# A change to a kernel

A Trainium2 kernel in raw Bass. Each change is traced through the code before it is run; then its result is given, and at the end why.

## The inputs

From the reference program:

~~~python
D_MODEL = 1024
BATCH = 1
SEQ = 1024
DEPTH = 1
D_MIX = D_MODEL
LRU_WIDTH = D_MIX // 2
LRU_BLOCKS = 8
LRU_BLOCK = LRU_WIDTH // LRU_BLOCKS
CONV_WIDTH = 4
LRU_C = 8.0
ATT_HEAD_DIM = 64
ATT_WIDTH = D_MIX - LRU_WIDTH
ATT_HEADS = ATT_WIDTH // (2 * ATT_HEAD_DIM)
ATT_V_DIM = 2 * ATT_HEAD_DIM
Q_BLOCK = 128
ROPE_THETA = 10000.0
D_FF = 4 * D_MODEL
NORM_EPS = 1e-6
IN_COLS = 2 * LRU_WIDTH + 3 * ATT_WIDTH
kernel_name = "hymba_style_rglru_diffattn_layer"
_drawn_inputs = setup_inputs
def setup_inputs(seed: int = 0) -> dict:
    key = jax.random.key(seed)
    ks = jax.random.split(key, 24)
    f32 = jnp.float32
    L = DEPTH
    def nrm(k, shape, scale):
        return jax.random.normal(k, shape, f32) * scale
    def gain(k, n):
        return 1.0 + 0.02 * jax.random.normal(k, (L, n), f32)
    u = jax.random.uniform(ks[10], (L, LRU_WIDTH), f32, 0.9, 0.999)
    a0 = u ** (1.0 / LRU_C)
    lru_lambda = jnp.log(a0) - jnp.log1p(-a0)
    return {
        "x": jax.random.normal(ks[0], (BATCH, SEQ, D_MODEL), f32),
        "norm_mix_pre": gain(ks[1], D_MODEL),
        "w_in": nrm(ks[2], (L, D_MODEL, IN_COLS), D_MODEL ** -0.5),
        "conv_w": nrm(ks[3], (L, CONV_WIDTH, LRU_WIDTH), CONV_WIDTH ** -0.5),
        "conv_b": nrm(ks[4], (L, LRU_WIDTH), 0.01),
        "w_gate_a": nrm(ks[5], (L, LRU_BLOCKS, LRU_BLOCK, LRU_BLOCK), LRU_BLOCK ** -0.5),
        "b_gate_a": nrm(ks[6], (L, LRU_WIDTH), 0.01),
        "w_gate_x": nrm(ks[7], (L, LRU_BLOCKS, LRU_BLOCK, LRU_BLOCK), LRU_BLOCK ** -0.5),
        "b_gate_x": nrm(ks[8], (L, LRU_WIDTH), 0.01),
        "lru_lambda": lru_lambda,
        "lambda_q1": nrm(ks[11], (L, ATT_HEAD_DIM), 0.1),
        "lambda_k1": nrm(ks[12], (L, ATT_HEAD_DIM), 0.1),
        "lambda_q2": nrm(ks[13], (L, ATT_HEAD_DIM), 0.1),
        "lambda_k2": nrm(ks[14], (L, ATT_HEAD_DIM), 0.1),
        "att_head_norm": gain(ks[15], ATT_V_DIM),
        "w_out": nrm(ks[16], (L, D_MIX, D_MODEL), D_MIX ** -0.5),
        "norm_mix_post": gain(ks[17], D_MODEL),
        "norm_mlp_pre": gain(ks[18], D_MODEL),
        "w_up": nrm(ks[19], (L, D_MODEL, D_FF), D_MODEL ** -0.5),
        "w_down": nrm(ks[20], (L, D_FF, D_MODEL), D_FF ** -0.5),
        "norm_mlp_post": gain(ks[21], D_MODEL),
    }
def setup_inputs(seed=0):
    import zlib
    import numpy as np
    out = dict(_drawn_inputs(seed))
    spreads = {}
    factors = {'b_gate_a': 64.0,
     'b_gate_x': 64.0,
     'att_head_norm': 4.179,
     'norm_mix_post': 10.267,
     'norm_mlp_pre': 40.568,
     'norm_mlp_post': 54.55,
     'conv_b': 5.164}
    for name, (base, spread) in spreads.items():
        noise = np.random.default_rng([zlib.crc32(name.encode()), seed]).standard_normal(out[name].shape)
        drawn = base * np.exp(spread * noise) if base else spread * noise
        out[name] = __import__('jax').numpy.asarray(drawn.astype(out[name].dtype))
    for name, factor in factors.items():
        out[name] = (out[name] * factor).astype(out[name].dtype)
    return out
~~~

## The kernel

This version passes the check below. Parts that the changes do not touch are left out, as marked.

~~~python
import math
from contextlib import ExitStack
import numpy as np
import concourse.bass as bass
from concourse import mybir
F32 = mybir.dt.float32
F32R = mybir.dt.float32r
ACT = mybir.ActivationFunctionType
ALU = mybir.AluOpType
AX = mybir.AxisListType
P = 128
D = 1024
T = 1024
KC = D // P
TT = T // P
HALF = 512
LRU = D // 2
LC = LRU // P
HEADS = 4
FF = 4 * D
TAPS = 4
EPS = 1e-6
LAM_INIT = 0.8 - 0.6 * math.exp(-0.3 * 0)
Q_SCALE = 64 ** -0.5
LRU_C = 8.0
GELU_A = 0.044715
GELU_S = 2.0 * math.sqrt(2.0 / math.pi)
MASKED = -1e30
N_LRU = 2 * LC
N_V = 4
N_QK = 2 * HEADS
N_OUT = 16
P_VA = N_LRU
P_VB = P_VA + N_V
P_QK = P_VB + N_V
P_OUT = P_QK + N_QK
P_UP = P_OUT + N_OUT
GROUPS = FF // (2 * P)
PIECES = P_UP + 4 * GROUPS
C_GPRE, C_GMLP = 0, KC
C_CONVW = 2 * KC
C_CONVB = C_CONVW + TAPS * LC
C_BA = C_CONVB + LC
C_BX = C_BA + LC
C_LAM = C_BX + LC
C_HEADG = C_LAM + LC
NCOLS = C_HEADG + 1
def build(nc, x, weights, gate_weights, columns, lam_rows, post_gains, rope, constants, out):
    with ExitStack() as ctx:
        ctx.enter_context(nc.allow_non_contiguous_dma(reason="small parameters"))
        base = (nc.sbuf_base + 63) // 64 * 64
        KB = 1024
        at_x = base
# ... lines 54 to 58 left out
        def sb(name, shape, dt, offset):
            return nc.alloc_sbuf_tensor_at(name, shape, dt, offset=offset)
        xh = sb("xh", [P, KC, T], F32R, at_x)
        xl = sb("xl", [P, KC, T], F32R, at_x + 32 * KB)
        yacc = [sb("yacc0", [P, 4, D], F32, at_x + 16 * KB), sb("yacc1", [P, 4, D], F32, at_x + 48 * KB)]
        x_b = yacc[0]
        hm_b = yacc[1]
        yh = sb("yh", [P, KC, T], F32R, at_y)
        yl = sb("yl", [P, KC, T], F32R, at_y + 32 * KB)
        u_t = sb("u_t", [P, LC, T], F32, at_y)
# ... lines 69 to 72 left out
        x_a = sb("x_a", [P, KC, T], F32, at_y)
        hm_a = sb("hm_a", [P, KC, T], F32, at_y + 32 * KB)
        x_sb = sb("x_sb", [P, TT, D], F32, at_v)
        v_t = sb("v_t", [P, TT, HALF], F32, at_v)
        h_sb = sb("h_sb", [P, TT, D], F32, at_v)
        raw = [sb(f"raw{s}", [P, D], F32, at_w + 4 * s * KB) for s in range(2)]
        wh = [sb(f"wh{s}", [P, D], F32R, at_w + (8 + 4 * s) * KB) for s in range(2)]
        wl = [sb(f"wl{s}", [P, D], F32R, at_w + (16 + 4 * s) * KB) for s in range(2)]
# ... lines 81 to 108 left out
        ident = small("ident", [P, P])
# ... lines 110 to 112 left out
        cols = small("cols", [P, NCOLS])
# ... lines 114 to 116 left out
        mean_sq = small("mean_sq", [P, 5, TT])
        var = small("var", [P, TT])
        root = small("root", [P, TT])
        t1 = small("t1", [P, TT])
        t2 = small("t2", [P, TT])
        rstd = small("rstd", [P, 4, TT])
# ... lines 123 to 136 left out
        pair = [ctx.enter_context(nc.psum_tensor(f"pair{j}", [P, 2 * HALF], F32)) for j in range(4)]
        def bank(b):
            return pair[b // 2][:, HALF * (b % 2):HALF * (b % 2) + HALF]
        def qk(n):
            return (u_t, xc_t)[n // 4][:, n % 4, :]
        def score_bank(s, m):
            b = HALF * (s % 2) if s % TT < 4 else 0
            return pair[m][:, b:]
        def sem(name):
            return ctx.enter_context(nc.semaphore(name))
# ... lines 147 to 150 left out
        raw_loaded = [sem(f"raw_loaded{s}") for s in range(2)]
        w_hi = sem("w_hi")
        w_lo = sem("w_lo")
        piece_used = sem("piece_used")
# ... lines 155 to 168 left out
        tr_done = sem("tr_done")
        tr_hi = sem("tr_hi")
        tr_lo = sem("tr_lo")
# ... lines 172 to 212 left out
        out_bank = sem("out_bank")
        y_copied = sem("y_copied")
        post_var = sem("post_var")
        post_root = sem("post_root")
        x_back = sem("x_back")
        y_scaled = sem("y_scaled")
        h_added = sem("h_added")
        g_post_loaded = sem("g_post_loaded")
        h_done = sem("h_done")
        h_squared = sem("h_squared")
        pre_var = sem("pre_var")
        pre_root = sem("pre_root")
        pre_rstd = sem("pre_rstd")
        hm_scaled = sem("hm_scaled")
        hm_scaled_v = sem("hm_scaled_v")
        acc_zero = sem("acc_zero")
        up_done = sem("up_done")
# ... lines 230 to 246 left out
        def mm3(pe, o, a_hi, a_lo, b_hi, b_lo, first, last):
            pe.matmul(o, a_hi, b_hi, start=first, stop=False)
            pe.matmul(o, a_hi, b_lo, start=False, stop=False)
            return pe.matmul(o, a_lo, b_hi, start=False, stop=last)
        def groups_upto(s):
            return sum(n % TT // 4 + 1 for n in range(s + 1))
        def last_pair(t):
            return (2 + t) % 4
# ... lines 255 to 257 left out
        UNITS = 2 * N_QK
        EARLY = 5
        steps = TT * HEADS
        def unit_bank(u):
            return bank(4 + u % 2 if u <= EARLY else 4)
        def unit_end(u):
            return 2 * (u - EARLY) + 1 if u > EARLY else 1
        MERGED = GROUPS - 2
        def used(p):
            def is_last(n):
                return (P_VA <= n < P_QK or n >= P_OUT) and (n - P_VA) % 4 == 3
            if P_QK <= p < P_OUT:
                return qk_bank, 2 * (p - P_QK) + 2
            quarters = sum(is_last(n) for n in range(p + 1))
            others = N_QK if p >= P_OUT else 0
            return (out_bank, 4 * quarters) if is_last(p) else (piece_used, p + 1 - quarters - others)
        def mixed_slot(k):
            return (k + LC) % KC
        def halves(ap):
            return ap.rearrange("p (a b) -> p a b", b=HALF)
        def tile_a(t_, t):
            return t_[:, 2 * t:2 * t + 2, HALF:T]
        def pieces_of(t):
            return t[:, :].rearrange("p (k c) -> p k c", c=P)
        @block.sync
        def _(sp):
# ... lines 284 to 304 left out
        def _(pool):
# ... lines 306 to 311 left out
            for c in range(LC):
                pool.wait_ge(mix_hi, c + 1)
                nc.gpsimd.tensor_tensor(xl[:, LC + c, :], gel[:, c, :], xh[:, LC + c, :].bitcast(F32),
                                        ALU.subtract).then_inc(lru_mixed, 1)
            pool.wait_ge(spread_done, 2 * HEADS)
            pool.dma_start(g_post[:, :], post_gains[0].partition_broadcast(P)).then_inc(g_post_loaded, 16)
            pool.wait_ge(mix_lo, HEADS)
            for t in range(TT // 2):
                pool.dma_start(tile_a(x_a, t), halves(x[0, P * t:P * t + P, :])).then_inc(x_back, 16)
            for half in range(2):
                if half == 1:
                    pool.wait_ge(out_bank, 3 * TT)
                    pool.dma_start(x_b[:, :, :], x[0, T // 2:T, :].rearrange("(t p) d -> p t d", p=P)
                                   ).then_inc(x_back, 16)
                for t in range(2):
                    pool.wait_ge(y_scaled, 4 * half + t + 1)
                    pool.wait_ge(x_back, 16 * (4 + half))
                    hv = halves(h_sb[:, 4 * half + t, :])
                    xv = halves(x_b[:, t, :]) if half else tile_a(x_a, t)
                    nc.gpsimd.tensor_tensor(hv, hv, xv, ALU.add).then_inc(h_added, 1)
            pool.wait_ge(h_done, 4)
            pool.wait_ge(h_added, 4)
            nc.gpsimd.memset(yacc[0][:, :, :], 0.0).then_inc(acc_zero, 1)
            pool.wait_ge(tr_done, 32)
            nc.gpsimd.memset(yacc[1][:, :, :], 0.0).then_inc(acc_zero, 1)
            for t in range(TT):
                d = slice(0, HALF) if t == TT - 1 else slice(0, D)
                pool.wait_ge(fin_scaled, t + 1)
                nc.gpsimd.tensor_tensor(h_sb[:, t, d], h_sb[:, t, d], yacc[t // 4][:, t % 4, d],
                                        ALU.add).then_inc(fin_done, 1)
        @block.tensor
        def _(pe):
            def transposes(tiles, b):
                for t in range(4):
                    mm = pe.transpose(bank(b)[:, P * t:P * t + P], tiles[t], ident[:, :])
                mm.then_inc(tr_done, 1)
            def feature_bank(slot, o, rh, rl, hf, split_from=None):
                tok = slice(HALF * hf, HALF * hf + HALF)
                for k in range(KC):
                    if split_from is not None:
                        pe.wait_ge(tr_lo, split_from + k + 1)
                    mm = mm3(pe, o, pieces_of(wh[slot])[:, k, :], pieces_of(wl[slot])[:, k, :],
                             rh[:, k, tok], rl[:, k, tok], k == 0, k == KC - 1)
                return mm
            def feature_piece(slot, out_pair, rh, rl):
                for hf in range(2):
                    yield feature_bank(slot, out_pair[:, HALF * hf:HALF * hf + HALF], rh, rl, hf)
            def token_piece(slot, j, tiles, bank0, copied=None, chunk=lambda k: k):
                for kk in range(2):
                    k = 2 * j + kk
                    w_cols = slice(HALF * kk, HALF * kk + HALF)
                    for n, t in enumerate(tiles):
                        tok = slice(P * t, P * t + P)
                        if k == 0 and copied is not None:
                            pe.wait_ge(copied[0], copied[1] + n + 1)
                        mm = mm3(pe, bank(bank0 + n), xh[:, chunk(k), tok], xl[:, chunk(k), tok], wh[slot][:, w_cols],
                                 wl[slot][:, w_cols], k == 0, k == KC - 1)
                        if k == KC - 1:
                            mm.then_inc(out_bank, 1)
                if j < KC // 2 - 1:
                    mm.then_inc(piece_used, 1)
# ... lines 373 to 505 left out
            def spread(h):
                pe.wait_ge(diag_done, h + 1)
                if h >= 2:
                    pe.wait_ge(o_norm, h - 1)
                for hf in range(2):
                    mm = pe.matmul(pair[2 + h % 2][:, HALF * hf:HALF * hf + HALF], ones[:, :],
                                   diag[:, h % 2, HALF * hf:HALF * hf + HALF], start=True, stop=True)
                    mm.then_inc(spread_done, 1)
            def hm_transposes(half, k):
                if half == 0:
                    tiles = [hm_a[:, 2 * t + k // 4, HALF + P * (k % 4):HALF + P * (k % 4) + P] for t in range(4)]
                else:
                    tiles = [hm_b[:, t, P * k:P * k + P] for t in range(4)]
                if k < 4:
                    pe.wait_ge(y_copied, 12 + 4 * half)
                else:
                    pe.wait_ge(tr_lo, 16 + 8 * half + k - 3)
                transposes(tiles, 4 * half + k % 4)
            for quarter in range(4):
                for j in range(4):
                    pe.wait_ge(w_lo, P_OUT + 4 * quarter + j + 1)
                    if quarter == 0:
                        if j < 2:
# ... lines 529 to 534 left out
                        if j == 2:
                            spread(2)
                            spread(3)
                    if quarter == 3 and j >= 2:
                        pe.wait_ge(hm_scaled, 4)
                        for k in range(4 * (j - 2), 4 * (j - 2) + 4):
                            hm_transposes(0, k)
                    token_piece(j % 2, j, range(4 * (quarter // 2), 4 * (quarter // 2) + 4), 4 * (quarter % 2),
                                (y_copied, 4 * quarter - 8) if quarter >= 2 else None, mixed_slot)
            def up(g2):
                for cc in range(2):
                    pe.wait_ge(w_lo, 2 * g2 + (P_UP - 2) + cc + 1)
                    for mm in feature_piece(cc, pair[cc], yh, yl):
                        mm.then_inc(up_done, 1)
            def up_waits(g2):
                pe.wait_ge(relu_done, 2 * g2)
            def down(g, par, wait_piece):
                pe.wait_ge(act_lo, 4 * g + 4)
                pe.wait_ge(w_lo, wait_piece)
                for t in range(TT):
                    if t >= 2 or not (isinstance(g, int) and g == 0):
                        pe.wait_ge(y_added, 8 * g + t - 1)
                    tok = slice(P * t, P * t + P)
                    for hf in range(2):
                        o = pair[2 + t % 2][:, HALF * hf:HALF * hf + HALF]
                        d = slice(HALF * hf, HALF * hf + HALF)
                        for cc in range(2):
                            a = 2 * par + cc
                            mm = mm3(pe, o, xh[:, a, tok], xl[:, a, tok], wdh[:, cc, d], wdl[:, cc, d], cc == 0,
                                     cc == 1)
                    mm.then_inc(down_done, 1)
# ... lines 566 to 596 left out
            for cc in range(2):
                pe.wait_ge(w_lo, P_UP + cc + 1)
                feature_bank(cc, bank(2 * cc), yh, yl, 0, 16).then_inc(up_done, 1)
            pe.wait_ge(hm_scaled, 6)
            pe.wait_ge(hm_scaled_v, 2)
            for k in range(KC):
                hm_transposes(1, k)
            for cc in range(2):
                feature_bank(cc, bank(2 * cc + 1), yh, yl, 1, 24).then_inc(up_done, 1)
            up_waits(2)
            up(2)
            down(0, 0, P_UP + 6)
# ... lines 609 to 622 left out
        def _(act):
            def hi(p, dst, slot_wait=None):
                s = slot_wait[2]
                act.wait_ge(raw_loaded[s], slot_wait[3])
                if slot_wait[0] is not None:
                    act.wait_ge(slot_wait[0], slot_wait[1])
                act.activation(dst, raw[s][:, :], ACT.Copy).then_inc(w_hi, 1)
            def hi_early(p):
                free = (None, None) if p < 2 else used(p - 2)
                hi(p, wh[p % 2][:, :], (*free, p % 2, 16 * (p // 2 + 1)))
# ... lines 633 to 649 left out
            def split_hi(n, dst, gain0, b):
                hf, k = divmod(n % 16, KC)
                act.wait_ge(tr_done, n + 1)
                act.activation(dst[:, k, HALF * hf:HALF * hf + HALF], bank(b), ACT.Copy,
                               scale=cols[:, gain0 + k:gain0 + k + 1]).then_inc(tr_hi, 1)
# ... lines 655 to 709 left out
            def v_copies(half):
                for t in range(4 * half, 4 * half + 4):
                    act.wait_ge(out_bank, t + 1)
                    act.activation(v_t[:, t, :], bank(t), ACT.Copy).then_inc(v_ready, 1)
# ... lines 714 to 787 left out
            for h in range(HEADS):
                if h % 2 == 0:
                    hi_early(P_OUT + 2 + h // 2)
                act.wait_ge(o_norm, h + 1)
                act.activation(xh[:, h, :], qk(2 * h), ACT.Copy).then_inc(mix_hi, 1)
            def roots(half, var_sem, root_sem):
                sl = slice(4 * half, 4 * half + 4)
                act.wait_ge(var_sem, half + 1)
                act.activation(root[:, sl], var[:, sl], ACT.Sqrt).then_inc(root_sem, 1)
            def copies(quarter):
                cols_ = slice(HALF * (quarter % 2), HALF * (quarter % 2) + HALF)
                for n in range(4):
                    t = 4 * (quarter // 2) + n
                    o = bank(4 * (quarter % 2) + n)
                    done = 4 * quarter + n
                    act.wait_ge(out_bank, TT + done + 1)
                    act.activation(h_sb[:, t, cols_], o, ACT.Copy)
                    if done >= 2:
                        act.wait_ge(y_copied, done - 1)
                    act.activation(junk[:, done % 2, 0:HALF], o, ACT.Square,
                                   accum_out=mean_sq[:, 4 if quarter % 2 else 1, t:t + 1]).then_inc(y_copied, 1)
            def h_squares(half, tiles):
                for t in tiles:
                    n = 4 * half + t
                    if t < 2:
                        act.wait_ge(h_added, 2 * half + t + 1)
                    else:
                        act.wait_ge(h_done, 2 * half + t - 1)
                    if n >= 2:
                        act.wait_ge(h_squared, n - 1)
                    act.wait_ge(y_copied, 8 * half + 8)
                    act.activation(junk[:, n % 2, :], h_sb[:, n, :], ACT.Square,
                                   accum_out=mean_sq[:, 2, n:n + 1]).then_inc(h_squared, 1)
            def hm_tiles(half):
                act.wait_ge(pre_rstd, half + 1)
                for t in range(2 if half else 4):
                    act.activation(halves(hm_b[:, t, :]) if half else tile_a(hm_a, t),
                                   halves(h_sb[:, 4 * half + t, :]), ACT.Copy,
                                   scale=rstd[:, 2, 4 * half + t:4 * half + t + 1]).then_inc(hm_scaled, 1)
            for quarter in range(2):
                p = P_OUT + 4 * quarter
                for j in range(4 if quarter == 0 else 2, 6):
                    hi_early(p + j)
# ... lines 831 to 833 left out
            roots(0, post_var, post_root)
            hi_early(p + 3)
            h_squares(0, (0, 1))
            hi_early(p + 4)
            h_squares(0, (2, 3))
            roots(0, pre_var, pre_root)
            hm_tiles(0)
            hi_early(p + 5)
            copies(2)
            p = P_OUT + 12
            hi_early(p + 2)
            for k in range(4):
                split_hi(16 + k, yh, C_GMLP, k)
            hi_early(p + 3)
            for k in range(4, KC):
                split_hi(16 + k, yh, C_GMLP, k % 4)
            hi_early(p + 4)
            copies(3)
            roots(1, post_var, post_root)
            hi_early(p + 5)
            h_squares(1, range(4))
            roots(1, pre_var, pre_root)
            hm_tiles(1)
            for k in range(KC):
                split_hi(24 + k, yh, C_GMLP, 4 + k % 4)
            def act_unit(g, par, cc, hf):
                first = isinstance(g, int) and g == 0
                n, slot = (2 * hf + cc, cc) if first else (4 * g + 2 * cc + hf, hf)
                act.wait_ge(up_done, n + 1)
                if not (first and hf == 0):
                    act.wait_ge(act_lo, n - 1)
                act.activation(relu[:, slot, :], bank(2 * cc + hf), ACT.Relu).then_inc(relu_done, 1)
                act.wait_ge(relu_done, n + 1)
                act.activation(xh[:, 2 * par + cc, HALF * hf:HALF * hf + HALF], relu[:, slot, :],
                               ACT.Square).then_inc(act_hi, 1)
# ... lines 869 to 875 left out
                    late = 2 if up_next else 0
                    w = (None, None) if isinstance(g, int) and g == 0 else (down_done, 8 * g)
                    hi(None, wdh[:, cc, :], (*w, cc, 32 * g + 16 * (P_UP // 2 + 2 + late // 2)))
            for hf in range(2):
                for cc in range(2):
                    act_unit(0, 0, cc, hf)
            act.wait_ge(h_squared, TT)
            for cc in range(2):
                hi(None, wh[cc][:, :], (up_done, 3 + cc, cc, 16 * (P_UP // 2 + 2)))
# ... lines 885 to 912 left out
        def _(dve):
            chain = [0]
            def link(ins):
                chain[0] += 1
                ins.then_inc(dve_chain, 1)
                dve.wait_ge(dve_chain, chain[0])
            def lo(dst, src_hi, s, n):
                dve.wait_ge(w_hi, n)
                dve.tensor_tensor(dst, raw[s][:, :], src_hi.bitcast(F32), ALU.subtract).then_inc(w_lo, 1)
            def lo_early(p):
                lo(wl[p % 2][:, :], wh[p % 2][:, :], p % 2, p + 1)
            def rsqrt_pre(sums, v, n, signal):
                dve.tensor_scalar(v, sums, 1.0 / n, EPS, ALU.mult, ALU.add).then_inc(signal, 1)
            def rsqrt_post(v, r, a, b, result, signal=None):
                link(dve.reciprocal(a, r))
                link(dve.tensor_tensor(b, v, a, ALU.mult))
                link(dve.scalar_tensor_tensor(b, b, -0.5, a, ALU.mult, ALU.mult))
                ins = dve.scalar_tensor_tensor(result, b, 1.5, a, ALU.add, ALU.mult)
                ins.then_inc(signal, 1) if signal else link(ins)
# ... lines 932 to 947 left out
            def split_lo(n, dst_h, dst_l, gain0, b):
                hf, k = divmod(n % 16, KC)
                cols_ = slice(HALF * hf, HALF * hf + HALF)
                dve.wait_ge(tr_hi, n + 1)
                dve.scalar_tensor_tensor(dst_l[:, k, cols_], bank(b), cols[:, gain0 + k:gain0 + k + 1],
                                         dst_h[:, k, cols_].bitcast(F32), ALU.mult,
                                         ALU.subtract).then_inc(tr_lo, 1)
# ... lines 955 to 1035 left out
            def rope_cos(n):
                dve.wait_ge(rope_loaded, 16)
                dve.wait_ge(q_copied, 2 * n + 2)
                dve.wait_ge(rot_loaded, 64 * (n + 1))
                dve.tensor_tensor(q_sb[:, n % 2, :], q_sb[:, n % 2, :], cos_t[:, 0, :], ALU.mult).then_inc(rope_step, 1)
            def rope_sin(n):
                dve.tensor_tensor(q_rot[:, :], q_rot[:, :], cos_t[:, 1, :], ALU.mult).then_inc(rope_step, 1)
                dve.wait_ge(rope_step, 2 * n + 2)
                dve.tensor_tensor(qk(n), q_sb[:, n % 2, :], q_rot[:, :], ALU.add).then_inc(qk_ready, 1)
# ... lines 1045 to 1056 left out
            def max_step(s):
                for m in range(2):
                    dve.wait_ge(scores, 2 * s + m + 1)
                    dve.tensor_reduce(negmax[:, s % 2, m:m + 1], score_bank(s, m)[:, 0:P * (s % TT + 1)], AX.X, ALU.max,
                                      negate=True).then_inc(maxed, 1)
# ... lines 1062 to 1089 left out
            for h in range(0, HEADS, 2):
# ... lines 1091 to 1097 left out
                for n in range(h, h + 2):
                    dve.wait_ge(o_norm, n + 1)
                    dve.wait_ge(mix_hi, LC + n + 1)
                    dve.tensor_tensor(xl[:, n, :], qk(2 * n), xh[:, n, :].bitcast(F32),
                                      ALU.subtract).then_inc(mix_lo, 1)
            def post_mean(half):
                sl = slice(4 * half, 4 * half + 4)
                dve.wait_ge(y_copied, 8 * half + 8)
                link(dve.tensor_tensor(mean_sq[:, 1, sl], mean_sq[:, 1, sl], mean_sq[:, 4, sl], ALU.add))
                rsqrt_pre(mean_sq[:, 1, sl], var[:, sl], D, post_var)
            def post_norm(half):
                sl = slice(4 * half, 4 * half + 4)
                dve.wait_ge(post_root, half + 1)
                rsqrt_post(var[:, sl], root[:, sl], t1[:, sl], t2[:, sl], rstd[:, 1, sl])
            def y_scale(half, tiles):
                for n in tiles:
                    t = 4 * half + n
                    dve.scalar_tensor_tensor(h_sb[:, t, :], h_sb[:, t, :], rstd[:, 1, t:t + 1], g_post[:, :],
                                             ALU.mult, ALU.mult).then_inc(y_scaled, 1)
            def x_add(half):
                dve.wait_ge(x_back, 16 * (4 + half))
                for n in range(2, 4):
                    t = 4 * half + n
                    dve.wait_ge(y_scaled, t + 1)
                    hv = halves(h_sb[:, t, :])
                    xv = halves(x_b[:, n, :]) if half else tile_a(x_a, n)
                    dve.tensor_tensor(hv, hv, xv, ALU.add).then_inc(h_done, 1)
            def pre_norm(half):
                sl = slice(4 * half, 4 * half + 4)
                dve.wait_ge(h_squared, 4 * half + 4)
                rsqrt_pre(mean_sq[:, 2, sl], var[:, sl], D, pre_var)
                dve.wait_ge(pre_root, half + 1)
                rsqrt_post(var[:, sl], root[:, sl], t1[:, sl], t2[:, sl], rstd[:, 2, sl], pre_rstd)
                if half == 1:
                    dve.wait_ge(pre_rstd, 2)
                    for t in range(2, 4):
                        dve.tensor_scalar(hm_b[:, t, :], h_sb[:, 4 + t, :], rstd[:, 2, 4 + t:5 + t], None,
                                          ALU.mult).then_inc(hm_scaled_v, 1)
            for quarter in range(2):
                for j in range(4 if quarter == 0 else 2, 6):
                    lo_early(P_OUT + 4 * quarter + j)
            dve.wait_ge(g_post_loaded, 16)
            p = P_OUT + 8
            post_mean(0)
            lo_early(p + 2)
            post_norm(0)
            y_scale(0, (0, 1))
            lo_early(p + 3)
            y_scale(0, (2, 3))
            x_add(0)
            lo_early(p + 4)
            pre_norm(0)
            lo_early(p + 5)
            p = P_OUT + 12
            lo_early(p + 2)
            for k in range(4):
                split_lo(16 + k, yh, yl, C_GMLP, k)
            lo_early(p + 3)
            for k in range(4, KC):
                split_lo(16 + k, yh, yl, C_GMLP, k % 4)
            lo_early(p + 4)
            post_mean(1)
            post_norm(1)
            y_scale(1, range(4))
            x_add(1)
            lo_early(p + 5)
            pre_norm(1)
            for k in range(KC):
                split_lo(24 + k, yh, yl, C_GMLP, 4 + k % 4)
            def act_unit(g, par, cc, hf):
                first = isinstance(g, int) and g == 0
                n, slot = (2 * hf + cc, cc) if first else (4 * g + 2 * cc + hf, hf)
                dve.wait_ge(act_hi, n + 1)
                dve.tensor_tensor(relu[:, slot, :], relu[:, slot, :], relu[:, slot, :],
                                  ALU.mult).then_inc(relu_sq, 1)
                dve.wait_ge(relu_sq, n + 1)
                tok = slice(HALF * hf, HALF * hf + HALF)
                dve.tensor_tensor(xl[:, 2 * par + cc, tok], relu[:, slot, :], xh[:, 2 * par + cc, tok].bitcast(F32),
                                  ALU.subtract).then_inc(act_lo, 1)
            def sums(g):
                for t in range(TT):
                    dve.wait_ge(down_done, 8 * g + t + 1)
                    y = yacc[t // 4][:, t % 4, :]
                    dve.tensor_tensor(y, y, pair[2 + t % 2][:, :], ALU.add).then_inc(y_added, 1)
            def act_group(g, par, up_next):
                for cc in range(2):
                    act_unit(g, par, cc, 0)
                    act_unit(g, par, cc, 1)
                    if up_next:
                        lo(wl[cc][:, :], wh[cc][:, :], cc, 4 * g + P_UP + 2 + cc + 1)
            def down_lo(g, up_next):
                for cc in range(2):
                    lo(wdl[:, cc, :], wdh[:, cc, :], cc, 4 * g + P_UP + (4 if up_next else 2) + cc + 1)
            for hf in range(2):
                for cc in range(2):
                    act_unit(0, 0, cc, hf)
            for cc in range(2):
                lo(wl[cc][:, :], wh[cc][:, :], cc, P_UP + 2 + cc + 1)
            down_lo(0, True)
            dve.wait_ge(acc_zero, 2)
            with dve.Fori(0, (GROUPS - 4) // 2) as i:
                for par in range(2):
# ... lines 1200 to 1239 left out
def row_pieces(w, n_cols):
    r = D // n_cols
    w = w.reshape(-1, r, P, w.shape[1] // n_cols, n_cols)
    return w.transpose(3, 0, 2, 1, 4).reshape(-1, P, D)
def column_pieces(w):
    return w.reshape(KC, P, -1, P).transpose(2, 1, 0, 3).reshape(-1, P, D)
# ... lines 1246 to 1259 left out
def lay_out_gates(wa, wx):
    g = np.zeros((P, LC, 2, P), np.float32)
    for n, w in enumerate((wa, wx)):
        for c in range(LC):
            for b in range(2):
                g[64 * b:64 * b + 64, c, n, 64 * b:64 * b + 64] = w[2 * c + b]
    return g
def lay_out_columns(i):
    def col(v):
        return np.asarray(v).reshape(-1, P).T
# ... lines 1270 to 1274 left out
def rope_tables():
    half = np.float32(32)
    freqs = np.float32(10000.0) ** (-np.arange(32, dtype=np.float32) / half)
    ang = np.arange(T, dtype=np.float32)[:, None] * freqs[None, :]
    cos, sin = np.cos(ang).T, np.sin(ang).T
    return np.stack([np.concatenate([cos] * 4), np.concatenate([-sin, sin] * 2)], 1).astype(np.float32)
def kernel(**inputs):
# ... lines 1282 to 1297 left out
    args = [nc.dram_tensor(n, a.shape, mybir.dt.from_np(a.dtype), kind="ExternalInput").ap()
            for n, a in arrays.items()]
    out = nc.dram_tensor("out", (1, T, D), F32, kind="ExternalOutput").ap()
# ... lines 1301 to 1303 left out
~~~

## The check

Each version is built for the chip and then run in the instruction-level simulator with its race detector on. The run must end, and the outputs must be finite and agree with the reference within bounds. A version can fail by a data race, a semaphore race, a deadlock, NaN or inf, wrong values, a read of memory that it has not written, or a refusal by the build. The simulator fills memory that was never written with NaN and refuses most reads of bytes that still belong to an earlier tile.

## Change 1, to the kernel above

~~~diff
--- before.py
+++ after.py
@@ -61,8 +61,7 @@
         xh = sb("xh", [P, KC, T], F32R, at_x)
         xl = sb("xl", [P, KC, T], F32R, at_x + 32 * KB)
         yacc = [sb("yacc0", [P, 4, D], F32, at_x + 16 * KB), sb("yacc1", [P, 4, D], F32, at_x + 48 * KB)]
-        x_b = yacc[0]
-        hm_b = yacc[1]
+        x_b = sb("x_b", [P, KC, T], F32, at_x)
         yh = sb("yh", [P, KC, T], F32R, at_y)
         yl = sb("yl", [P, KC, T], F32R, at_y + 32 * KB)
         u_t = sb("u_t", [P, LC, T], F32, at_y)
@@ -215,6 +214,7 @@
         post_var = sem("post_var")
         post_root = sem("post_root")
         x_back = sem("x_back")
+        x_back_late = sem("x_back_late")
         y_scaled = sem("y_scaled")
         h_added = sem("h_added")
         g_post_loaded = sem("g_post_loaded")
@@ -266,6 +266,8 @@
         def used(p):
             def is_last(n):
                 return (P_VA <= n < P_QK or n >= P_OUT) and (n - P_VA) % 4 == 3
+            if p >= P_UP - 2:
+                return piece_used, 2 * LC + 2 * N_V - 2 + 9 + p - (P_UP - 2) + 1
             if P_QK <= p < P_OUT:
                 return qk_bank, 2 * (p - P_QK) + 2
             quarters = sum(is_last(n) for n in range(p + 1))
@@ -277,6 +279,13 @@
             return ap.rearrange("p (a b) -> p a b", b=HALF)
         def tile_a(t_, t):
             return t_[:, 2 * t:2 * t + 2, HALF:T]
+        def tile_b(n):
+            return x_b[:, 2 * n:2 * n + 2, 0:HALF]
+        def late_out(j):
+            if j < 2:
+                return xl[:, 4 * j:4 * j + 2, 0:HALF], xl[:, 4 * j + 2:4 * j + 4, 0:HALF]
+            return halves(wh[j - 2][:, :]), halves(wl[j - 2][:, :])
+        late = [(0, 1), (2,), (3,)]
         def pieces_of(t):
             return t[:, :].rearrange("p (k c) -> p k c", c=P)
         @block.sync
@@ -318,22 +327,18 @@
             pool.wait_ge(mix_lo, HEADS)
             for t in range(TT // 2):
                 pool.dma_start(tile_a(x_a, t), halves(x[0, P * t:P * t + P, :])).then_inc(x_back, 16)
+            pool.wait_ge(out_bank, 2 * TT)
+            for n in range(TT // 2):
+                t = TT // 2 + n
+                pool.dma_start(tile_b(n), halves(x[0, P * t:P * t + P, :])).then_inc(x_back_late, 16)
+            for t in range(2):
+                pool.wait_ge(y_scaled, t + 1)
+                pool.wait_ge(x_back, 16 * 4)
+                hv = halves(h_sb[:, t, :])
+                nc.gpsimd.tensor_tensor(hv, hv, tile_a(x_a, t), ALU.add).then_inc(h_added, 1)
+            pool.wait_ge(tr_done, 32)
             for half in range(2):
-                if half == 1:
-                    pool.wait_ge(out_bank, 3 * TT)
-                    pool.dma_start(x_b[:, :, :], x[0, T // 2:T, :].rearrange("(t p) d -> p t d", p=P)
-                                   ).then_inc(x_back, 16)
-                for t in range(2):
-                    pool.wait_ge(y_scaled, 4 * half + t + 1)
-                    pool.wait_ge(x_back, 16 * (4 + half))
-                    hv = halves(h_sb[:, 4 * half + t, :])
-                    xv = halves(x_b[:, t, :]) if half else tile_a(x_a, t)
-                    nc.gpsimd.tensor_tensor(hv, hv, xv, ALU.add).then_inc(h_added, 1)
-            pool.wait_ge(h_done, 4)
-            pool.wait_ge(h_added, 4)
-            nc.gpsimd.memset(yacc[0][:, :, :], 0.0).then_inc(acc_zero, 1)
-            pool.wait_ge(tr_done, 32)
-            nc.gpsimd.memset(yacc[1][:, :, :], 0.0).then_inc(acc_zero, 1)
+                nc.gpsimd.memset(yacc[half][:, :, :], 0.0).then_inc(acc_zero, 1)
             for t in range(TT):
                 d = slice(0, HALF) if t == TT - 1 else slice(0, D)
                 pool.wait_ge(fin_scaled, t + 1)
@@ -511,17 +516,46 @@
                     mm = pe.matmul(pair[2 + h % 2][:, HALF * hf:HALF * hf + HALF], ones[:, :],
                                    diag[:, h % 2, HALF * hf:HALF * hf + HALF], start=True, stop=True)
                     mm.then_inc(spread_done, 1)
-            def hm_transposes(half, k):
-                if half == 0:
-                    tiles = [hm_a[:, 2 * t + k // 4, HALF + P * (k % 4):HALF + P * (k % 4) + P] for t in range(4)]
-                else:
-                    tiles = [hm_b[:, t, P * k:P * k + P] for t in range(4)]
-                if k < 4:
-                    pe.wait_ge(y_copied, 12 + 4 * half)
-                else:
-                    pe.wait_ge(tr_lo, 16 + 8 * half + k - 3)
-                transposes(tiles, 4 * half + k % 4)
-            for quarter in range(4):
+            def first_half_transposes():
+                pe.wait_ge(hm_scaled, 4)
+                for k in range(KC):
+                    if k == 0:
+                        pe.wait_ge(y_copied, 12)
+                    elif k >= 4:
+                        pe.wait_ge(tr_lo, 16 + k - 3)
+                    transposes([hm_a[:, 2 * t + k // 4, HALF + P * (k % 4):HALF + P * (k % 4) + P] for t in range(4)],
+                               k % 4)
+            def late_transposes(n0):
+                for b in range(4):
+                    if n0 == 0 and b == 0:
+                        pe.wait_ge(y_copied, 16)
+                        pe.wait_ge(hm_scaled, 6)
+                    elif n0 == 2:
+                        pe.wait_ge(hm_scaled_v, 2)
+                        pe.wait_ge(tr_lo, 24 + 2 * b + 2)
+                    for k in (2 * b, 2 * b + 1):
+                        for n in (n0, n0 + 1):
+                            at = 2 * P * (k % 2) + P * (n - n0)
+                            mm = pe.transpose(bank(4 + b)[:, at:at + P],
+                                              tile_b(n)[:, k // 4, P * (k % 4):P * (k % 4) + P], ident[:, :])
+                    mm.then_inc(tr_done, 1)
+            def late_tiles(tiles, order):
+                for j in order:
+                    w_h, w_l = late_out(j)
+                    pe.wait_ge(w_lo, P_UP - 4 + j + 1)
+                    for n in tiles:
+                        tok = slice(P * (4 + n), P * (4 + n) + P)
+                        if j == order[0]:
+                            pe.wait_ge(y_copied, 4 + n + 1)
+                        for kk in range(2):
+                            k = mixed_slot(2 * j + kk)
+                            mm = mm3(pe, bank(4 + n), xh[:, k, tok], xl[:, k, tok], w_h[:, kk, :], w_l[:, kk, :],
+                                     j == order[0] and kk == 0, j == order[-1] and kk == 1)
+                        if j == order[-1]:
+                            mm.then_inc(out_bank, 1)
+                    if tiles == late[-1] and j >= 2:
+                        mm.then_inc(piece_used, 1)
+            for quarter in range(3):
                 for j in range(4):
                     pe.wait_ge(w_lo, P_OUT + 4 * quarter + j + 1)
                     if quarter == 0:
@@ -535,12 +569,12 @@
                         if j == 2:
                             spread(2)
                             spread(3)
-                    if quarter == 3 and j >= 2:
-                        pe.wait_ge(hm_scaled, 4)
-                        for k in range(4 * (j - 2), 4 * (j - 2) + 4):
-                            hm_transposes(0, k)
                     token_piece(j % 2, j, range(4 * (quarter // 2), 4 * (quarter // 2) + 4), 4 * (quarter % 2),
-                                (y_copied, 4 * quarter - 8) if quarter >= 2 else None, mixed_slot)
+                                (y_copied, 0) if quarter == 2 else None, mixed_slot)
+            late_tiles(late[0], (0, 1, 2, 3))
+            first_half_transposes()
+            late_tiles(late[1], (2, 3, 0, 1))
+            late_tiles(late[2], (2, 3, 0, 1))
             def up(g2):
                 for cc in range(2):
                     pe.wait_ge(w_lo, 2 * g2 + (P_UP - 2) + cc + 1)
@@ -597,12 +631,9 @@
             for cc in range(2):
                 pe.wait_ge(w_lo, P_UP + cc + 1)
                 feature_bank(cc, bank(2 * cc), yh, yl, 0, 16).then_inc(up_done, 1)
-            pe.wait_ge(hm_scaled, 6)
-            pe.wait_ge(hm_scaled_v, 2)
-            for k in range(KC):
-                hm_transposes(1, k)
+                late_transposes(2 * cc)
             for cc in range(2):
-                feature_bank(cc, bank(2 * cc + 1), yh, yl, 1, 24).then_inc(up_done, 1)
+                feature_bank(cc, bank(2 * cc + 1), yh, yl, 1, 32).then_inc(up_done, 1)
             up_waits(2)
             up(2)
             down(0, 0, P_UP + 6)
@@ -794,9 +825,15 @@
                 sl = slice(4 * half, 4 * half + 4)
                 act.wait_ge(var_sem, half + 1)
                 act.activation(root[:, sl], var[:, sl], ACT.Sqrt).then_inc(root_sem, 1)
-            def copies(quarter):
+            def late_root(n, var_sem, root_sem):
+                sl = slice(4 + late[n][0], 4 + late[n][-1] + 1)
+                act.wait_ge(var_sem, n + 2)
+                act.activation(root[:, sl], var[:, sl], ACT.Sqrt).then_inc(root_sem, 1)
+            def copies(quarter, tiles=range(4)):
                 cols_ = slice(HALF * (quarter % 2), HALF * (quarter % 2) + HALF)
-                for n in range(4):
+                if quarter == 3 and tiles[0] >= 2:
+                    act.wait_ge(h_squared, 4 + tiles[0])
+                for n in tiles:
                     t = 4 * (quarter // 2) + n
                     o = bank(4 * (quarter % 2) + n)
                     done = 4 * quarter + n
@@ -809,21 +846,35 @@
             def h_squares(half, tiles):
                 for t in tiles:
                     n = 4 * half + t
-                    if t < 2:
-                        act.wait_ge(h_added, 2 * half + t + 1)
+                    if n < 2:
+                        act.wait_ge(h_added, n + 1)
                     else:
-                        act.wait_ge(h_done, 2 * half + t - 1)
+                        act.wait_ge(h_done, n - 1)
                     if n >= 2:
                         act.wait_ge(h_squared, n - 1)
-                    act.wait_ge(y_copied, 8 * half + 8)
+                    act.wait_ge(y_copied, 12 + max(t, 1) + 1 if half else 8)
                     act.activation(junk[:, n % 2, :], h_sb[:, n, :], ACT.Square,
                                    accum_out=mean_sq[:, 2, n:n + 1]).then_inc(h_squared, 1)
             def hm_tiles(half):
                 act.wait_ge(pre_rstd, half + 1)
                 for t in range(2 if half else 4):
-                    act.activation(halves(hm_b[:, t, :]) if half else tile_a(hm_a, t),
+                    act.activation(tile_b(t) if half else tile_a(hm_a, t),
                                    halves(h_sb[:, 4 * half + t, :]), ACT.Copy,
                                    scale=rstd[:, 2, 4 * half + t:4 * half + t + 1]).then_inc(hm_scaled, 1)
+            def late_hi(j):
+                p = P_UP - 4 + j
+                if j < 2:
+                    act.wait_ge(out_bank, 2 * TT)
+                else:
+                    act.wait_ge(*used(p - 4))
+                act.wait_ge(raw_loaded[p % 2], 16 * (p // 2 + 1))
+                act.activation(late_out(j)[0], halves(raw[p % 2][:, :]), ACT.Copy).then_inc(w_hi, 1)
+            def late_highs(n0):
+                for k in range(KC):
+                    act.wait_ge(tr_done, 24 + 2 * n0 + k // 2 + 1)
+                    act.activation(yh[:, k, HALF + P * n0:HALF + P * n0 + 2 * P],
+                                   bank(4 + k // 2)[:, 2 * P * (k % 2):2 * P * (k % 2) + 2 * P], ACT.Copy,
+                                   scale=cols[:, C_GMLP + k:C_GMLP + k + 1]).then_inc(tr_hi, 1)
             for quarter in range(2):
                 p = P_OUT + 4 * quarter
                 for j in range(4 if quarter == 0 else 2, 6):
@@ -834,28 +885,33 @@
             roots(0, post_var, post_root)
             hi_early(p + 3)
             h_squares(0, (0, 1))
-            hi_early(p + 4)
+            late_hi(0)
+            late_hi(1)
             h_squares(0, (2, 3))
             roots(0, pre_var, pre_root)
             hm_tiles(0)
-            hi_early(p + 5)
+            late_hi(2)
             copies(2)
-            p = P_OUT + 12
-            hi_early(p + 2)
+            late_hi(3)
+            copies(3, (0, 1))
             for k in range(4):
                 split_hi(16 + k, yh, C_GMLP, k)
-            hi_early(p + 3)
+            late_root(0, post_var, post_root)
             for k in range(4, KC):
                 split_hi(16 + k, yh, C_GMLP, k % 4)
-            hi_early(p + 4)
-            copies(3)
-            roots(1, post_var, post_root)
-            hi_early(p + 5)
-            h_squares(1, range(4))
-            roots(1, pre_var, pre_root)
+            h_squares(1, (0, 1))
+            copies(3, (2,))
+            late_root(1, post_var, post_root)
+            late_root(0, pre_var, pre_root)
             hm_tiles(1)
-            for k in range(KC):
-                split_hi(24 + k, yh, C_GMLP, 4 + k % 4)
+            hi_early(P_UP)
+            hi_early(P_UP + 1)
+            h_squares(1, (2,))
+            copies(3, (3,))
+            late_root(1, pre_var, pre_root)
+            late_root(2, post_var, post_root)
+            h_squares(1, (3,))
+            late_root(2, pre_var, pre_root)
             def act_unit(g, par, cc, hf):
                 first = isinstance(g, int) and g == 0
                 n, slot = (2 * hf + cc, cc) if first else (4 * g + 2 * cc + hf, hf)
@@ -876,9 +932,12 @@
                     late = 2 if up_next else 0
                     w = (None, None) if isinstance(g, int) and g == 0 else (down_done, 8 * g)
                     hi(None, wdh[:, cc, :], (*w, cc, 32 * g + 16 * (P_UP // 2 + 2 + late // 2)))
-            for hf in range(2):
-                for cc in range(2):
-                    act_unit(0, 0, cc, hf)
+            for cc in range(2):
+                act.wait_ge(tr_done, 28)
+                act_unit(0, 0, cc, 0)
+                late_highs(2 * cc)
+            for cc in range(2):
+                act_unit(0, 0, cc, 1)
             act.wait_ge(h_squared, TT)
             for cc in range(2):
                 hi(None, wh[cc][:, :], (up_done, 3 + cc, cc, 16 * (P_UP // 2 + 2)))
@@ -1100,70 +1159,97 @@
                     dve.wait_ge(mix_hi, LC + n + 1)
                     dve.tensor_tensor(xl[:, n, :], qk(2 * n), xh[:, n, :].bitcast(F32),
                                       ALU.subtract).then_inc(mix_lo, 1)
-            def post_mean(half):
-                sl = slice(4 * half, 4 * half + 4)
-                dve.wait_ge(y_copied, 8 * half + 8)
+            def post_mean(sl, last):
+                dve.wait_ge(y_copied, last)
                 link(dve.tensor_tensor(mean_sq[:, 1, sl], mean_sq[:, 1, sl], mean_sq[:, 4, sl], ALU.add))
                 rsqrt_pre(mean_sq[:, 1, sl], var[:, sl], D, post_var)
-            def post_norm(half):
-                sl = slice(4 * half, 4 * half + 4)
-                dve.wait_ge(post_root, half + 1)
+            def post_norm(sl, n):
+                dve.wait_ge(post_root, n + 1)
                 rsqrt_post(var[:, sl], root[:, sl], t1[:, sl], t2[:, sl], rstd[:, 1, sl])
-            def y_scale(half, tiles):
-                for n in tiles:
-                    t = 4 * half + n
+            def y_scale(tiles):
+                for t in tiles:
                     dve.scalar_tensor_tensor(h_sb[:, t, :], h_sb[:, t, :], rstd[:, 1, t:t + 1], g_post[:, :],
                                              ALU.mult, ALU.mult).then_inc(y_scaled, 1)
-            def x_add(half):
-                dve.wait_ge(x_back, 16 * (4 + half))
-                for n in range(2, 4):
-                    t = 4 * half + n
+            def pre_mean(sl, last):
+                dve.wait_ge(h_squared, last)
+                rsqrt_pre(mean_sq[:, 2, sl], var[:, sl], D, pre_var)
+            def pre_norm(sl, n):
+                dve.wait_ge(pre_root, n + 1)
+                rsqrt_post(var[:, sl], root[:, sl], t1[:, sl], t2[:, sl], rstd[:, 2, sl], pre_rstd)
+            def late_slice(n):
+                return slice(4 + late[n][0], 4 + late[n][-1] + 1)
+            def late_mean(n):
+                post_mean(late_slice(n), 12 + late[n][-1] + 1)
+            def late_sum(n):
+                post_norm(late_slice(n), n + 1)
+                for m in late[n]:
+                    t = 4 + m
+                    y_scale((t,))
+                    dve.wait_ge(x_back_late, 16 * 4)
                     dve.wait_ge(y_scaled, t + 1)
                     hv = halves(h_sb[:, t, :])
-                    xv = halves(x_b[:, n, :]) if half else tile_a(x_a, n)
-                    dve.tensor_tensor(hv, hv, xv, ALU.add).then_inc(h_done, 1)
-            def pre_norm(half):
-                sl = slice(4 * half, 4 * half + 4)
-                dve.wait_ge(h_squared, 4 * half + 4)
-                rsqrt_pre(mean_sq[:, 2, sl], var[:, sl], D, pre_var)
-                dve.wait_ge(pre_root, half + 1)
-                rsqrt_post(var[:, sl], root[:, sl], t1[:, sl], t2[:, sl], rstd[:, 2, sl], pre_rstd)
-                if half == 1:
-                    dve.wait_ge(pre_rstd, 2)
-                    for t in range(2, 4):
-                        dve.tensor_scalar(hm_b[:, t, :], h_sb[:, 4 + t, :], rstd[:, 2, 4 + t:5 + t], None,
-                                          ALU.mult).then_inc(hm_scaled_v, 1)
+                    dve.tensor_tensor(hv, hv, tile_b(m), ALU.add).then_inc(h_done, 1)
+            def late_scale(n):
+                dve.wait_ge(pre_rstd, n + 2)
+                for m in late[n]:
+                    t = 4 + m
+                    dve.tensor_scalar(tile_b(m), halves(h_sb[:, t, :]), rstd[:, 2, t:t + 1], None,
+                                      ALU.mult).then_inc(hm_scaled_v, 1)
+            def late_lo(j):
+                p = P_UP - 4 + j
+                w_h, w_l = late_out(j)
+                dve.wait_ge(w_hi, p + 1)
+                dve.tensor_tensor(w_l, halves(raw[p % 2][:, :]), w_h.bitcast(F32), ALU.subtract).then_inc(w_lo, 1)
+            def late_lows(n0):
+                for k in range(KC):
+                    c = slice(HALF + P * n0, HALF + P * n0 + 2 * P)
+                    dve.wait_ge(tr_hi, 24 + 4 * n0 + k - k % 2 + 2)
+                    dve.scalar_tensor_tensor(yl[:, k, c], bank(4 + k // 2)[:, 2 * P * (k % 2):2 * P * (k % 2) + 2 * P],
+                                             cols[:, C_GMLP + k:C_GMLP + k + 1], yh[:, k, c].bitcast(F32),
+                                             ALU.mult, ALU.subtract).then_inc(tr_lo, 1)
             for quarter in range(2):
                 for j in range(4 if quarter == 0 else 2, 6):
                     lo_early(P_OUT + 4 * quarter + j)
             dve.wait_ge(g_post_loaded, 16)
             p = P_OUT + 8
-            post_mean(0)
+            first = slice(0, 4)
+            post_mean(first, 8)
             lo_early(p + 2)
-            post_norm(0)
-            y_scale(0, (0, 1))
+            post_norm(first, 0)
+            y_scale((0, 1))
             lo_early(p + 3)
-            y_scale(0, (2, 3))
-            x_add(0)
-            lo_early(p + 4)
-            pre_norm(0)
-            lo_early(p + 5)
-            p = P_OUT + 12
-            lo_early(p + 2)
+            y_scale((2, 3))
+            late_lo(0)
+            late_lo(1)
+            dve.wait_ge(x_back, 16 * 4)
+            for t in range(2, 4):
+                dve.wait_ge(y_scaled, t + 1)
+                hv = halves(h_sb[:, t, :])
+                dve.tensor_tensor(hv, hv, tile_a(x_a, t), ALU.add).then_inc(h_done, 1)
+            pre_mean(first, 4)
+            pre_norm(first, 0)
+            late_lo(2)
+            late_lo(3)
             for k in range(4):
                 split_lo(16 + k, yh, yl, C_GMLP, k)
-            lo_early(p + 3)
+            late_mean(0)
             for k in range(4, KC):
                 split_lo(16 + k, yh, yl, C_GMLP, k % 4)
-            lo_early(p + 4)
-            post_mean(1)
-            post_norm(1)
-            y_scale(1, range(4))
-            x_add(1)
-            lo_early(p + 5)
-            pre_norm(1)
-            for k in range(KC):
-                split_lo(24 + k, yh, yl, C_GMLP, 4 + k % 4)
+            late_sum(0)
+            late_mean(1)
+            pre_mean(late_slice(0), 6)
+            late_sum(1)
+            pre_norm(late_slice(0), 1)
+            lo_early(P_UP)
+            lo_early(P_UP + 1)
+            late_mean(2)
+            pre_mean(late_slice(1), 7)
+            late_sum(2)
+            pre_norm(late_slice(1), 2)
+            late_scale(1)
+            pre_mean(late_slice(2), 8)
+            pre_norm(late_slice(2), 3)
+            late_scale(2)
             def act_unit(g, par, cc, hf):
                 first = isinstance(g, int) and g == 0
                 n, slot = (2 * hf + cc, cc) if first else (4 * g + 2 * cc + hf, hf)
@@ -1188,9 +1274,11 @@
             def down_lo(g, up_next):
                 for cc in range(2):
                     lo(wdl[:, cc, :], wdh[:, cc, :], cc, 4 * g + P_UP + (4 if up_next else 2) + cc + 1)
-            for hf in range(2):
-                for cc in range(2):
-                    act_unit(0, 0, cc, hf)
+            for cc in range(2):
+                act_unit(0, 0, cc, 0)
+                late_lows(2 * cc)
+            for cc in range(2):
+                act_unit(0, 0, cc, 1)
             for cc in range(2):
                 lo(wl[cc][:, :], wh[cc][:, :], cc, P_UP + 2 + cc + 1)
             down_lo(0, True)
~~~

### Trace

1. The hunks, in order.
   - Buffers: `x_b` becomes a full alias of `xh`, and `hm_b` goes.
   - Semaphore `x_back_late` is new. `used` gets a case for p >= P_UP-2.
   - `tile_b`, `late_out` and `late = [(0, 1), (2,), (3,)]` are new.
   - Pool: four late x DMAs, two adds, both memsets after `tr_done` 32.
   - PE: quarter 3 becomes `late_tiles`. Transposes become `first_half_transposes` and `late_transposes`.
   - ACT: `late_root`, split `copies(3, ...)`, `late_hi`, `late_highs`.
   - DVE: means, norms and adds per late slice, `late_lo`, `late_lows`.
   - First act units are interleaved with the late splits.

2. Does the x DMA overwrite live `xh`? `tile_b(n)` is chunks 2n, 2n+1, tokens 0:512. `out_bank` counts 8 for V, 12 after quarter 0, 16 after quarter 1. Tokens 0:512 are the stationary operands of quarters 0 and 1 only, and MATMULs complete in program order. `pool.wait_ge(out_bank, 2 * TT)` is 16. Later tiles read tokens 512 up, which are disjoint.

3. `late_out(0)` and `late_out(1)` use `xl` chunks 0-1/2-3 and 4-5/6-7, tokens 0:512. ACT waits `out_bank` 16. DVE writes the low part only after `w_hi` p+1, so it inherits that wait.

4. Piece numbers: P_OUT=24, P_UP=40. ACT's printed order is 35, 36, 37, 38, 39, 40, 41, and DVE's is the same. Late pieces 38 and 39 go into `wh[0]` and `wh[1]`, last holding 34 and 35.
   - `used(34)`: 4 lasts, 8 others, so `piece_used` 23. PE gives 8+6+3+3+3 = 23 at quarter 2, j=2.
   - `used(35)`: `out_bank` 20, the end of quarter 2.
   - `used(38)`: 8+8-2+9+1 = 24; `used(39)`: 25. `late_tiles(late[2], (2, 3, 0, 1))` increments at j=2, then j=3: 24, 25. Each follows the last read of that slot.

5. PSUM in `late_tiles`: the first visit waits `y_copied` 4+n+1, when ACT has read bank 4+n from quarter 1. Each n has its own bank, one start and one stop, so interleaving tiles 0 and 1 clears no other group's bits. `out_bank` gets 21, 22, 23, 24; `copies(3)` waits 8+12+n+1 = 21..24. All eight chunks are covered in either order. Operand slices are [P,128] by [P,512].

6. `first_half_transposes` wants `hm_scaled` 4 and `y_copied` 12, both before `copies(3, (0, 1))` on ACT. For k>=4 it wants `tr_lo` 17..20, freeing banks 0..3. `feature_bank(0, bank 0)` asks only `tr_lo` 17 at k=0, while bank 0 is read again at k=4. Can it start early? `w_lo` 41 precedes it, and `lo_early(P_UP)` follows all eight `split_lo`, so no.

7. Statistics slices are columns 4:6, 6:7, 7:8. `late_mean` waits `y_copied` 14, 15, 16. `post_var` reaches 2, 3, 4, and `late_root` waits n+2. `post_norm(…, n + 1)` waits `post_root` n+2. The pre side counts 2, 3, 4 likewise. `var` is reused by both: `pre_mean(late_slice(0))` follows `late_sum(0)`, which waited `post_root` 2, so ACT's read is over. `root` is rewritten after `pre_var`, later than the linked reciprocal. Both reuses are ordered.

8. `junk`: `h_squares` n=4, 5 wait `y_copied` 14. `copies(3,(2,))` uses slot 0 after `h_squared` 6. n=6 waits `y_copied` 15. `copies(3,(3,))` uses slot 1 after `h_squared` 7. n=7 waits `y_copied` 16. `h_done` is 2 from the first half, then 3..6; `h_squares` waits n-1, giving 3..6.

9. Is there a cycle among ACT, DVE and PE?
   - ACT copies tiles 4, 5 after PE's `late[0]`, which needs `w_lo` 40; `late_hi(3)` and `late_lo(3)` precede on both queues.
   - DVE `late_mean(0)` lets ACT give `post_root` 2. `late_sum(0)` gives `h_done` 4, and ACT squares and gives `h_squared` 6.
   - PE `late[1]` gives `out_bank` 23, ACT `y_copied` 15, DVE `late_mean(1)`, `pre_mean`; ACT roots; `late_sum(1)`, `pre_norm(…, 1)` give `pre_rstd` 2 for `hm_tiles(1)`.
   - `hi_early(40)` needs `piece_used` 24 from PE's `late[2]`, which waits for none of these.
   - ACT `h_squares(1,(2,))` needs `h_done` 5, given. Then `y_copied` 16 feeds `late_mean(2)`, `post_var` 4, `h_done` 6, `h_squared` 8, `pre_rstd` 4.
   No cycle. Raw slots are refilled by unprinted sync lines; release needs only earlier lows.

10. Late transposes. `tr_done` is 24 after the first half, 28 after tiles 0, 1, 32 after tiles 2, 3. `late_transposes(0)` waits `y_copied` 16 and `hm_scaled` 6: banks 4-7 are free. `late_highs(0)` waits 25..28, `late_highs(2)` 29..32. `late_lows` waits `tr_hi` 24+4·n0+k-k%2+2: 26, 26, 28, … 32, then 34..40. The skill's PSUM page says two engines reading one bank and quadrant collide; both ACT reads of a bank finish before DVE's. PE reuses bank 4+b after `tr_lo` 26+2b, both DVE reads done.

11. Layout: `at = 2 * P * (k % 2) + P * (n - n0)` puts two tiles of chunk k in 256 adjacent columns, copied to tokens 512+128·n0. Tile n's features k·128 sit at `[k//4, 128·(k%4)]`. Correct for k=0, 5, 7.

12. `feature_bank(…, 1, 32)` waits `tr_lo` 33..40. At 32+k+1 chunk k has both token pairs. `down(0…)` writes banks 4-7 after PE saw 40.

13. Act-unit overwrite: `act_unit(0,0,0,0)` writes `xh[:,0,0:512]`, part of `tile_b(0)`. `act.wait_ge(tr_done, 28)` comes first, when tiles 0 and 1 are transposed. `late_transposes(2)` needs `tr_lo` from DVE `late_lows(0)`, which follows `act_unit(0,0,0,0)`, needing only `up_done` 1. ACT's second unit needs `up_done` 2, issued before `late_transposes(2)`. No cycle.

14. `yacc` memsets cover `xh` and `xl` chunks 4-7. `tr_done` 32 means tiles 2, 3 and late weights are read. The removed `h_done` and `h_added` waits guarded first-half order. The surviving chain through `hm_scaled_v` and PE is stronger.

15. Second-half `yh`/`yl` alias `x_a`/`hm_a`. The adds finished before `h_squared` 4, and the `hm_a` transposes are within `tr_done` 24. Ordered.

16. Python scope: `late = 2 if up_next else 0` uses `up_next`, so it belongs to the partly printed `act_group`-like helper, local there; `late_root` sees the outer list. DVE's `first = slice(0, 4)` is shadowed locally in `act_unit`. Other uses of `x_b` or `hm_b` in unprinted lines cannot be checked.

17. Weighing: no count, bank or alias examined fails. The riskiest access is ACT's write of `xh[:,0,0:512]` over scaled tile 4, closed by `act.wait_ge(tr_done, 28)`; next is the shared read of banks 4-7, closed by the `tr_hi` formula. The forecast is that the version passes, with residual risk in unprinted lines.

Verdict before the run: it passes the check (chance of passing: 86 in 100).

### Result

The version passed the check. It also gave the right result on a Trainium2 chip.

## Why change 1 passed

A near version failed with a semaphore race:

~~~text
SemaphoreRace: Pool (I-207) waits for semaphore $174 x_back >= 64, which can be met by Pool (I-196) (incremented it to 16), Pool (I-197) (incremented it to 32), Pool (I-198) (incremented it to 48), Pool (I-199) (incremented it to 64) and also by Pool (I-201) (incremented it to 80), Pool (I-202) (incremented it to 96), Pool (I-203) (incremented it to 112), Pool (I-204) (incremented it to 128): on hardware the wait may pass after either.
~~~

From that version to this one:

~~~diff
--- before.py
+++ after.py
@@ -215,4 +215,5 @@
         post_root = sem("post_root")
         x_back = sem("x_back")
+        x_back_late = sem("x_back_late")
         y_scaled = sem("y_scaled")
         h_added = sem("h_added")
@@ -330,5 +331,5 @@
             for n in range(TT // 2):
                 t = TT // 2 + n
-                pool.dma_start(tile_b(n), halves(x[0, P * t:P * t + P, :])).then_inc(x_back, 16)
+                pool.dma_start(tile_b(n), halves(x[0, P * t:P * t + P, :])).then_inc(x_back_late, 16)
             for t in range(2):
                 pool.wait_ge(y_scaled, t + 1)
@@ -831,4 +832,6 @@
             def copies(quarter, tiles=range(4)):
                 cols_ = slice(HALF * (quarter % 2), HALF * (quarter % 2) + HALF)
+                if quarter == 3 and tiles[0] >= 2:
+                    act.wait_ge(h_squared, 4 + tiles[0])
                 for n in tiles:
                     t = 4 * (quarter // 2) + n
@@ -850,5 +853,5 @@
                     if n >= 2:
                         act.wait_ge(h_squared, n - 1)
-                    act.wait_ge(y_copied, 8 * half + 8)
+                    act.wait_ge(y_copied, 12 + max(t, 1) + 1 if half else 8)
                     act.activation(junk[:, n % 2, :], h_sb[:, n, :], ACT.Square,
                                    accum_out=mean_sq[:, 2, n:n + 1]).then_inc(h_squared, 1)
@@ -1183,5 +1186,5 @@
                     t = 4 + m
                     y_scale((t,))
-                    dve.wait_ge(x_back, 16 * 8)
+                    dve.wait_ge(x_back_late, 16 * 4)
                     dve.wait_ge(y_scaled, t + 1)
                     hv = halves(h_sb[:, t, :])
@@ -1201,5 +1204,5 @@
                 for k in range(KC):
                     c = slice(HALF + P * n0, HALF + P * n0 + 2 * P)
-                    dve.wait_ge(tr_hi, 24 + 4 * n0 + k + 1)
+                    dve.wait_ge(tr_hi, 24 + 4 * n0 + k - k % 2 + 2)
                     dve.scalar_tensor_tensor(yl[:, k, c], bank(4 + k // 2)[:, 2 * P * (k % 2):2 * P * (k % 2) + 2 * P],
                                              cols[:, C_GMLP + k:C_GMLP + k + 1], yh[:, k, c].bitcast(F32),
~~~

The easiest place to break was the early reload of `x`. The late DMAs now wait only for `out_bank` 16 and are issued before Pool waits for the first four. The near version counted both sets on `x_back`.

The message shows I-196 to I-199 taking it to 64 and I-201 to I-204 to 128, with Pool's I-207 waiting for 64, the line `pool.wait_ge(x_back, 16 * 4)`. The rule behind the message: where a wait counts DMA increments, as here, an increment that it did not count must be ordered after the wait or after the increments that the wait counted. The skill's DMA page gives the mechanism: each DMA posts increments from up to 16 engines that finish independently, so 64 can include late-load increments while a first-half tile is still landing.

Here the late loads use `.then_inc(x_back_late, 16)`. On `x_back`, 64 therefore needs all four first loads in full. DVE waits `dve.wait_ge(x_back_late, 16 * 4)`, the full total of the late four, before reading `tile_b(m)`.

The original kernel also used `x_back` for its later load. There the load stood behind `out_bank` 24 and, on Pool's queue, behind the first half's `x_back` wait.

The trace in hindsight. The forecast was right, but no step decided the point the near run exposes. `x_back_late` is named in step 1, and step 2 tests only the overwrite through `out_bank` 16; the counts of `x_back` and `x_back_late` are never tested. Step 17 ranks other accesses as riskiest.

Step 14 is false in "guarded first-half order". In the old code `h_done` and `h_added` each rose by two per half, so 4 meant both halves, including the second half's reads of `x_b = yacc[0]`. Its conclusion holds: `tr_done` 32 follows those adds.

The counts in steps 4, 7, 8, 10 and 12 recount correctly. Steps 9 and 16 leave unprinted lines open; the passing run settles those for the checker, and the chip result was right.

To carry over. When a change issues a second set of DMAs ordered neither after the wait on the first set nor after the first set's increments, check whether both increment one semaphore. A partial total then does not show which set landed; a semaphore per set, waited at its full total, does.
